# A change to a kernel

A Trainium2 kernel in Tile for eight cores. Each change is traced through the code before it is run; then its result is given, and at the end why.

## The inputs

From the reference program:

~~~python
D_MODEL = 1024
BATCH = 1
SEQ = 2048
DEPTH = 1
GRID_W = 64
EPS = 1e-6
D_MIX = D_MODEL
NA_HEAD_DIM = 64
NA_WIDTH = D_MIX // 2
NA_HEADS = NA_WIDTH // NA_HEAD_DIM
NA_KH = 8
NA_KW = 16
DN_HEAD_DIM = 128
DN_WIDTH = D_MIX - NA_WIDTH
DN_HEADS = DN_WIDTH // DN_HEAD_DIM
DN_CONV = 5
DN_CHUNK = 64
IN_SIZES = (NA_WIDTH,) * 4 + (DN_WIDTH,) * 4 + (DN_HEADS,) * 4
D_IN = sum(IN_SIZES)
kernel_name = 'hymba_natten_gdn_encoder'
_drawn_inputs = setup_float32
def setup_float32(seed: int = 0) -> dict:
    key = jax.random.key(0)
    ks = jax.random.split(key, 12)
    f32 = jnp.float32
    x = jax.random.normal(ks[0], (BATCH, SEQ, D_MODEL), f32)
    norm_w = 1.0 + 0.02 * jax.random.normal(ks[1], (DEPTH, D_MODEL), f32)
    w_in = jax.random.normal(ks[2], (DEPTH, D_MODEL, D_IN), f32) * D_MODEL ** -0.5
    qk_gain_q = 1.0 + 0.02 * jax.random.normal(ks[3], (DEPTH, NA_HEAD_DIM), f32)
    qk_gain_k = 1.0 + 0.02 * jax.random.normal(ks[4], (DEPTH, NA_HEAD_DIM), f32)
    rpb = 0.02 * jax.random.normal(ks[5], (DEPTH, NA_HEADS, 2 * NA_KH - 1, 2 * NA_KW - 1), f32)
    conv_w = jax.random.normal(ks[6], (DEPTH, DN_CONV, 3 * DN_WIDTH), f32) * DN_CONV ** -0.5
    a_log = jnp.log(jax.random.uniform(ks[7], (DEPTH, 2, DN_HEADS), f32, 1.0, 16.0))
    u = jax.random.uniform(ks[8], (DEPTH, 2, DN_HEADS), f32)
    dt = jnp.exp(u * (jnp.log(0.1) - jnp.log(0.001)) + jnp.log(0.001))
    dt_bias = dt + jnp.log(-jnp.expm1(-dt))
    dn_norm_w = 1.0 + 0.02 * jax.random.normal(ks[9], (DEPTH, DN_HEAD_DIM), f32)
    w_out = jax.random.normal(ks[10], (DEPTH, D_MIX, D_MODEL), f32) * D_MIX ** -0.5
    return {'x': x, 'norm_w': norm_w, 'w_in': w_in, 'qk_gain_q': qk_gain_q, 'qk_gain_k': qk_gain_k,
            'rpb': rpb, 'conv_w': conv_w, 'a_log': a_log, 'dt_bias': dt_bias,
            'dn_norm_w': dn_norm_w, 'w_out': w_out}
def setup_float32(seed=0):
    import zlib
    import numpy as np
    out = dict(_drawn_inputs(seed))
    spreads = {}
    factors = {'norm_w': 4.299, 'qk_gain_q': 8.0, 'qk_gain_k': 8.0, 'rpb': 121.18, 'dn_norm_w': 20.246}
    for name, (base, spread) in spreads.items():
        noise = np.random.default_rng([zlib.crc32(name.encode()), seed]).standard_normal(out[name].shape)
        drawn = base * np.exp(spread * noise) if base else spread * noise
        out[name] = __import__('jax').numpy.asarray(drawn.astype(out[name].dtype))
    for name, factor in factors.items():
        out[name] = (out[name] * factor).astype(out[name].dtype)
    return out
def setup_inputs():
    return {k: jnp.asarray(v).astype(jnp.bfloat16) for k, v in setup_float32(0).items()}
~~~

## The kernel

This version passes the check below. Parts that the changes do not touch are left out, as marked.

~~~python
import numpy as np
import concourse.bass as bass
from concourse.replica_groups import CoreAddress, get_dma_mask_from_physical, logical_to_physical_core_id
from concourse import mybir
F32 = mybir.dt.float32
BF = mybir.dt.bfloat16
ACT = mybir.ActivationFunctionType
ALU = mybir.AluOpType
AX = mybir.AxisListType
EPS = 1e-6
NEG = -1.0e9
def input_shard_spec():
    return {}
def _bf(a):
    import ml_dtypes
    return np.ascontiguousarray(a.astype(ml_dtypes.bfloat16))
def _consts():
    i = np.arange(128)
    eye = np.eye(128, dtype=np.float32)
    rev = eye[::-1]
    q = np.arange(64)
    per = []
# ... lines 23 to 28 left out
        cs = np.clip(q - 8 + t, 0, 48)
# ... lines 30 to 37 left out
    per = np.stack(per)
# ... lines 39 to 52 left out
    ni32 = np.tile(-np.concatenate([np.eye(32)] * 4, 0), (1, 8))
    ni64 = np.tile(-np.concatenate([np.eye(64)] * 2, 0), (1, 8))
# ... lines 55 to 61 left out
def kernel(tc, ins, outs):
    nc = tc.nc
    V, A, G, T, SP = nc.vector, nc.scalar, nc.gpsimd, nc.tensor, nc.sync
    out = outs[0][0]
    pid = nc.partition_id()
# ... lines 67 to 75 left out
        def __init__(self, eng):
            self.eng = eng
        def __getattr__(self, name):
            f = getattr(self.eng, name)
            return lambda *a, **k: pin(f(*a, **k))
    V_, A_, G_, T_ = Pinned(V), Pinned(A), Pinned(G), Pinned(T)
    from contextlib import ExitStack, nullcontext
    def queued():
        last = next((i for i in reversed(nc.cur_bb.bb.instructions) if i.engine == mybir.EngineType.Pool), None)
        return tc.issue_after(last) if last is not None else nullcontext()
    st = ExitStack()
    with st:
        E = st.enter_context
        cp = E(tc.tile_pool(name="cp", bufs=1))
        wp = E(tc.tile_pool(name="wp", bufs=1))
        tp = E(tc.tile_pool(name="tp", bufs=2))
        op = E(tc.tile_pool(name="op", bufs=1))
        dp = E(tc.tile_pool(name="dp", bufs=1, space=bass.MemoryType.DRAM))
        PS = bass.MemoryType.PSUM
        pp = E(tc.tile_pool(name="pp", bufs=2, space=PS))
        pav = E(tc.tile_pool(name="pav", bufs=1, space=PS))
        gd = E(tc.tile_pool(name="gd", bufs=4, space=PS))
        ppt = E(tc.tile_pool(name="ppt", bufs=1, space=PS))
        early = ExitStack()
        ep = early.enter_context(tc.tile_pool(name="ep", bufs=1))
        KB = 1024
        per = cp.tile([128, 340], BF, name="per")
        A.dma_start(out=per[:], in_=c_per[bass.ds(t, 1)].rearrange("o p c -> (o p) c"))
        PT, TAP, CM, ID = per[:, 0:128], per[:, 128:144], per[:, 144:208], per[:, 208:336]
        xn = []
        for i in range(10):
            xn.append(op.tile([128, 1024], BF, name="x%d" % i, offset=2 * KB * i))
        def loadx(i):
            SP.dma_start(out=xn[i][:], in_=ins["x"][0][bass.ds(128 * i + t * (1920 - 256 * i), 128), :])
        W = ep.tile([128, 8, 1040], BF, name="W")
        wv = ins["w_in"][0].rearrange("(k p) c -> p k c", p=128)
        CO = {4: 0, 5: 128, 6: 256, 2: 400, 3: 528, 7: 656, 0: 784, 1: 912}
        def loadw(j):
            SP.dma_start(out=W[:, :, CO[j]:CO[j] + 128], in_=wv[:, :, bass.ds(hg * 128 + j * 512, 128)])
        nw = cp.tile([128, 8], BF, name="nw")
        A.dma_start(out=nw[:], in_=ins["norm_w"][0].rearrange("(k p) -> p k", p=128), allow_slow_non_contiguous=True)
        cwn = cp.tile([5, 3, 128], BF, name="cwn")
        G.dma_start(out=cwn[:], in_=ins["conv_w"][0].rearrange("k (j c) -> k j c", j=3)[:, :, bass.ds(hg * 128, 128)])
        gab = cp.tile([128, 2, 8], BF, name="gab")
        G.dma_start(out=gab[:, 0, :], in_=ins["a_log"][0].rearrange("d h -> (d h)").partition_broadcast(128))
        G.dma_start(out=gab[:, 1, :], in_=ins["dt_bias"][0].rearrange("d h -> (d h)").partition_broadcast(128))
# ... lines 122 to 130 left out
        SP.dma_start(out=W[:, :, 384:400], in_=wv[:, :, 4096:4112])
        fc = cp.tile([128, 256], F32, name="fc")
        SP.dma_start(out=fc[:], in_=c_f[:])
        sh = cp.tile([128, sh_np.shape[1]], BF, name="sh")
        SP.dma_start(out=sh[:], in_=c_sh[:])
# ... lines 136 to 139 left out
        OFFD, BLK = sh[:, 128:256], sh[:, 256:384]
        CUMB = [sh[:, 1856:1984], sh[:, 1984:2112]]
# ... lines 142 to 144 left out
        CUM = [fc[:, 0:128], fc[:, 128:256]]
        AMASK = [sh[:, 1600:1728], sh[:, 1728:1856]]
        A.preload_act_table_set("natural_log_exp_and_others")
        epsc = cp.tile([128, 1], F32, name="epsc")
        mh = cp.tile([128, 16], F32, name="mh")
        G_.memset(mh[:], -0.5)
        G_.memset(epsc[:], EPS)
        idle = ep.tile([128, 512], BF, name="idle")
        V_.memset(idle[:], 0.0)
        spin = ppt.tile([128, 512], F32, name="spin", tag="pt")
        def spins(n):
            for _ in range(n):
                T_.matmul(spin[:], lhsT=idle[:, 0:128], rhs=idle[:], start=True, stop=True)
        spins(10)
        nwf = cp.tile([128, 8], F32, name="nwf")
        V_.tensor_copy(nwf[:], nw[:])
        gq = cp.tile([128, 2], BF, name="gq")
# ... lines 162 to 164 left out
        dnw = cp.tile([128, 128], BF, name="dnw")
        SP.dma_start(out=dnw[:], in_=ins["dn_norm_w"][0].partition_broadcast(128))
        rp = cp.tile([2, 465], BF, name="rp")
        SP.dma_start(out=rp[:], in_=ins["rpb"][0][bass.ds(hg * 2, 2)].rearrange("h a b -> h (a b)"))
        tt = cp.tile([2, 2], F32, name="tt")
        HM = cp.tile([128, 2], F32, name="HM")
        gqf = cp.tile([128, 2], F32, name="gqf")
        ones = cp.tile([128, 2], BF, name="ones")
        gaf = cp.tile([128, 4], F32, name="gaf")
        xT = ep.tile([128, 8, 1280], BF, name="xT")
        g16 = wp.tile([128, 8, 16], F32, name="g16")
        pre = ep.tile([128, 3, 1028], BF, name="pre")
        cw = cp.tile([128, 16], F32, name="cw")
        CD = ep.tile([128, 15, 128], BF, name="CD")
        gsel = cp.tile([128, 2, 2, 8], F32, name="gsel")
        gg = cp.tile([128, 2, 8], F32, name="gg")
        t1 = cp.tile([128, 2, 8], F32, name="t1")
        t2 = cp.tile([128, 2, 8], F32, name="t2")
        beta = cp.tile([128, 2, 8], F32, name="beta")
        Gp = cp.tile([128, 2, 8], F32, name="Gp")
        nGp = cp.tile([128, 2, 8], F32, name="nGp")
        tot = cp.tile([128, 2, 8], F32, name="tot")
        ghl = cp.tile([128, 3, 2, 8], BF, name="ghl")
        gr = cp.tile([128, 2, 8], F32, name="gr")
        dec = wp.tile([128, 16, 2, 128], BF, name="dec")
        eG = cp.tile([128, 2, 8], F32, name="eG")
        eT = cp.tile([128, 2, 8], F32, name="eT")
        eL = cp.tile([128, 2, 8], F32, name="eL")
        eLb = cp.tile([128, 2, 8], BF, name="eLb")
        eGb = cp.tile([128, 2, 8], BF, name="eGb")
        dq = wp.tile([128, 2, 8, 128], BF, name="dq")
        vt = wp.tile([128, 10, 2, 65], BF, name="vt")
        rpt = cp.tile([2, 15, 128], BF, name="rpt")
        SS, RS, XS, PX, PD = {}, {}, {}, {}, {}
        def sumsq(i):
            junk = ep.tile([128, 1024], BF, name="junk")
            ss = ep.tile([128, 1], F32, name="ss", bufs=4)
            A_.activation(junk[:], xn[i][:], ACT.Square, scale=1.0 / 32, accum_out=ss[:])
            RS[i] = ep.tile([128, 1], F32, name="rs", bufs=4)
            G_.tensor_scalar(RS[i][:], ss[:], EPS, None, ALU.add)
            G_.tensor_tensor(RS[i][:], RS[i][:], mh[:, 0:1], ALU.pow)
        def scale_x(i):
            XS[i] = ep.tile([128, 1024], BF, name="xs", bufs=2)
            V_.tensor_scalar(XS[i][:], xn[i][:], RS[i][:, 0:1], None, ALU.mult)
        def turn_x(i):
            PX[i] = pp.tile([128, 8, 128], BF, name="px", tag="pp")
            for k in range(8):
                T_.transpose(PX[i][:, k, :], XS[i][:, k * 128:k * 128 + 128], PT)
        def keep_x(i):
            V_.tensor_copy(xT[:, :, i * 128:i * 128 + 128], PX[i][:])
        def scale_w(eng, c0, c1):
            for k in range(8):
                eng.tensor_scalar(W[:, k, c0:c1], W[:, k, c0:c1], nwf[:, k:k + 1], None, ALU.mult)
        def diag(eng, js):
            for j in js:
                if eng is A_:
                    A_.activation(CD[:, j, :], ID, ACT.Copy, scale=cw[:, j:j + 1])
                else:
                    eng.tensor_scalar(CD[:, j, :], ID, cw[:, j:j + 1], None, ALU.mult)
        def dn_mms(j, g):
            PD[j, g] = gd.tile([128, 512], F32, name="pdn", tag="gd")
            for k in range(8):
                T_.matmul(PD[j, g][:], lhsT=W[:, k, j * 128:j * 128 + 128], rhs=xT[:, k, g * 512:g * 512 + 512], start=(k == 0), stop=(k == 7))
        def dn_keep(j, g, eng=None):
            (V_.tensor_copy if eng is V_ else A_.copy)(pre[:, j, 2 + g * 512:2 + g * 512 + 512], PD[j, g][:])
        def gate_mms(i):
            for k in range(8):
                T_.matmul(pg16[:, i, :], lhsT=xT[:, k, i * 128:i * 128 + 128], rhs=W[:, k, 384:400], start=(k == 0), stop=(k == 7))
        def U(d, c):
            return (c // 4) * 8 + d * 4 + c % 4
        def decay_mms(g, d):
            pg = gd.tile([128, 4, 128], F32, name="pg", tag="gd")
            T_.matmul(pg[:], lhsT=ID, rhs=AMASK[d].unsqueeze(1).to_broadcast([128, 4, 128]), start=True, stop=True)
            for c in range(4):
                for w in range(3):
                    T_.matmul(pg[:, c, :], lhsT=ghl[:, w, d, g * 4 + c:g * 4 + c + 1].to_broadcast([128, 128]), rhs=CUMB[d], start=False, stop=True, skip_group_check=True)
            V_.tensor_copy(tot[:, d, g * 4:g * 4 + 4].unsqueeze(2), pg[:, :, (127 if d == 0 else 0):(128 if d == 0 else 1)])
            for c in range(4):
                A_.activation(dec[:, U(d, g * 4 + c), 0, :], pg[:, c, :], ACT.Exp, bias=nGp[:, d, g * 4 + c:g * 4 + c + 1])
        pcw = gd.tile([128, 16], F32, name="pcw", tag="gd")
# ... lines 245 to 281 left out
        pg16 = pav.tile([128, 8, 16], F32, name="pg16", tag="av")
# ... lines 283 to 314 left out
        gp = pav.tile([128, 16], F32, name="gp", tag="av")
# ... lines 316 to 338 left out
        ph = pav.tile([128, 3, 2], F32, name="ph", tag="av")
# ... lines 340 to 351 left out
        sT = wp.tile([128, 3, 1024], BF, name="sT")
        s2 = ep.tile([128, 2, 1024], BF, name="s2")
        pns = cp.tile([128, 2, 8], F32, name="pns")
        eqn = cp.tile([128, 8], F32, name="eqn")
        rk2 = cp.tile([128, 8], F32, name="rk2")
        rk = cp.tile([128, 8], F32, name="rk")
        bh = cp.tile([128, 2, 8], BF, name="bh")
        bv = cp.tile([128, 2, 8], BF, name="bv")
        nbe = cp.tile([128, 2, 8], BF, name="nbe")
        db_ = wp.tile([128, 16, 128], BF, name="db_")
        def conv(j, g):
            sl = slice(g * 512, g * 512 + 512)
            p = gd.tile([128, 512], F32, name="pcv", tag="gd")
            for k in range(5):
                T_.matmul(p[:], lhsT=CD[:, j * 5 + k, :], rhs=pre[:, j, g * 512 + k:g * 512 + k + 512], start=(k == 0), stop=(k == 4))
            A_.activation(sT[:, j, sl], p[:], ACT.Silu)
            if j == 1:
                V_.tensor_tensor(s2[:, j, sl], sT[:, j, sl], sT[:, j, sl], ALU.mult)
            elif j == 0:
                G_.tensor_tensor(s2[:, j, sl], sT[:, j, sl], sT[:, j, sl], ALU.mult)
        def norms(j, g):
            cs = slice(g * 4, g * 4 + 4)
            pn = pav.tile([128, 4], F32, name="pn", tag="av")
# ... lines 375 to 389 left out
        def offd(g):
            cs = slice(g * 4, g * 4 + 4)
            for d in range(2):
                u0 = U(d, g * 4)
                pb = gd.tile([128, 512], F32, name="pb", tag="gd")
                T_.matmul(pb[:], lhsT=OFFD, rhs=db_[:, u0:u0 + 4, :].rearrange("p a b -> p (a b)"), start=True, stop=True)
                V_.tensor_tensor(dec[:, u0:u0 + 4, 1, :], pb[:].rearrange("p (a b) -> p a b", a=4), dec[:, u0:u0 + 4, 0, :], ALU.mult)
            for d in range(2):
                V_.scalar_tensor_tensor(nbe[:, d, cs], bh[:, d, cs], -1.0, eG[:, d, cs], ALU.mult, ALU.mult)
        AQ = op.tile([128, 16, 2, 128], BF, name="AQ", offset=0)
        UW = op.tile([128, 16, 256], BF, name="UW", offset=8 * KB)
        Z7 = op.tile([128, 16, 128], BF, name="Z7", offset=16 * KB)
        IN = wp.tile([128, 16, 2, 128], BF, name="IN")
        KD = wp.tile([128, 16, 128], BF, name="KD")
        ready = [0]
        def local(g):
            us = slice(g * 8, g * 8 + 8)
            R = tp.tile([128, 8, 256], BF, name="R")
            qn = tp.tile([128, 4, 3, 128], BF, name="qn")
            for c2 in range(2):
                pk = gd.tile([128, 2, 2, 128], F32, name="pk", tag="gd")
# ... lines 411 to 417 left out
            for c2 in range(2):
                pt = gd.tile([128, 2, 3, 128], BF, name="pt", tag="gd")
# ... lines 420 to 425 left out
            NT = lambda u: IN[:, g * 8 + u, 1, :]
            XZ = None
            def rhs_part(i):
                cs = slice(g * 4, g * 4 + 4)
                for d in range(2):
                    ul = slice(d * 4, d * 4 + 4)
                    gu = slice(g * 8 + d * 4, g * 8 + d * 4 + 4)
                    br = lambda a: a[:, d, cs].unsqueeze(2).to_broadcast([128, 4, 128])
                    if i == 0:
                        G_.tensor_tensor(R[:, ul, 0:128], qn[:, :, 2, :], br(bv), ALU.mult)
                    elif i == 2:
                        V_.tensor_tensor(R[:, ul, 128:256], qn[:, :, 1, :], br(nbe), ALU.mult)
                    elif i == 1:
                        G_.tensor_tensor(KD[:, gu, :], qn[:, :, 1, :], br(eLb), ALU.mult)
            px = gd.tile([128, 8, 32], F32, name="px2", tag="gd")
            for lv in range(5):
                pe = gd.tile([128, 8, 32], F32, name="pe", tag="gd") if lv else px
# ... lines 443 to 449 left out
                Ee = tp.tile([128, 8, 32], BF, name="Ee", bufs=3)
# ... lines 451 to 454 left out
                if lv == 0:
                    X = Ee
                    px = gd.tile([128, 8, 32], F32, name="px2", tag="gd")
                    T_.matmul(px[:].rearrange("p a b -> p (a b)"), lhsT=ID, rhs=X[:].rearrange("p a b -> p (a b)"), start=True, stop=True)
                else:
# ... lines 460 to 463 left out
                    if not last:
                        X = tp.tile([128, 8, 32], BF, name="X", bufs=3)
                        A_.copy(X[:], px[:])
                if not last:
                    Z = tp.tile([128, 8, 32], BF, name="Z", bufs=3)
                    V_.transpose(Z[:].rearrange("p a b -> p (a b)"), X[:].rearrange("p a b -> p (a b)"))
                else:
                    XZ = tp.tile([128, 2, 8, 64], BF, name="XZ64")
# ... lines 472 to 480 left out
            pe = gd.tile([128, 8, 64], F32, name="pe6", tag="gd")
# ... lines 482 to 486 left out
            E6 = tp.tile([128, 8, 64], BF, name="E6")
            V_.tensor_tensor(E6[:].rearrange("p (d u) c -> p d u c", d=2), pe[:].rearrange("p (d u) c -> p d u c", d=2),
                            M64.unsqueeze(2).to_broadcast([128, 2, 4, 64]), ALU.mult)
            XZ6 = tp.tile([128, 2, 8, 64], BF, name="XZ6")
            yield
            for w in range(2):
                pw = gd.tile([128, 8, 64], F32, name="pw", tag="gd")
# ... lines 494 to 506 left out
            p7 = gd.tile([128, 4, 64], F32, name="p7", tag="gd")
# ... lines 508 to 510 left out
            T7 = tp.tile([128, 4, 64], BF, name="T7")
            V_.tensor_copy(T7[:], p7[:])
            yield
            p8 = gd.tile([128, 4, 64], F32, name="p8", tag="gd")
# ... lines 515 to 520 left out
            for d in range(2):
                pus = []
                for u2 in (2 * d, 2 * d + 1):
                    pu = gd.tile([128, 2, 256], F32, name="pu", tag="gd")
# ... lines 525 to 534 left out
                for u2 in (2 * d, 2 * d + 1):
                    pa = gd.tile([128, 2, 2, 128], F32, name="pa", tag="gd")
# ... lines 537 to 551 left out
        zs = wp.tile([128, 8, 256], BF, name="zs")
        Vd = dp.tile([1280, 130], BF, name="Vd")
        POST = []
        def natural(i):
            n = 384 if i < 8 else 128
            p = pp.tile([128, 512], F32, name="pnat", tag="pp")
# ... lines 558 to 561 left out
            def post():
                V_.tensor_copy(vt[:, i, :, 0:64], p[:, 0:128].rearrange("p (h d) -> p h d", h=2))
                if i < 8:
                    A_.activation(zs[:, i, :], p[:, 128:384], ACT.Silu)
                    G_.tensor_tensor(zs[:, i, 128:256], zs[:, i, 128:256], dnw[:], ALU.mult)
                SP.dma_start(out=Vd[i * 128:i * 128 + 128, :], in_=vt[:, i].rearrange("p h d -> p (h d)"))
                if i == 7:
                    A_.preload_act_table_set("natural_log_exp_and_others")
            POST.append(post)
        qT = wp.tile([128, 1024], BF, name="qT")
        kT = wp.tile([128, 1280], BF, name="kT")
        def qk(dst, c0, gi, s0, n, late=False):
            p = gd.tile([128, 512], F32, name="pqk", tag="gd") if late else pp.tile([128, 512], F32, name="pqk", tag="pp")
# ... lines 575 to 578 left out
            sq = tp.tile([128, 512], BF, name="sq")
            A_.activation(sq[:, 0:n], p[:, 0:n], ACT.Square)
            def post():
                pm = gd.tile([128, 512], F32, name="pm", tag="gd") if late else pav.tile([128, 512], F32, name="pm", tag="av")
                T_.matmul(pm[:, 0:n], lhsT=BLK, rhs=sq[:, 0:n], start=True, stop=True)
                rr = ep.tile([128, 512], F32, name="rr", bufs=1)
                A_.activation(rr[:, 0:n], pm[:, 0:n], ACT.Ln, bias=epsc[:])
                A_.activation(rr[:, 0:n], rr[:, 0:n], ACT.Exp, scale=-0.5)
                POST.append(lambda: V_.scalar_tensor_tensor(dst[:, s0:s0 + n], p[:, 0:n], gqf[:, gi:gi + 1], rr[:, 0:n], ALU.mult, ALU.mult))
            POST.append(post)
        def drain():
            now = POST[:]
            del POST[:]
            for f in now:
                f()
# ... lines 594 to 597 left out
        def filler():
            drain()
            if cur[0] is None:
                cur[0] = next(units, None)
                if cur[0] is None:
                    return False
            if next(cur[0], "end") == "end":
                cur[0] = None
            return True
        Sb = wp.tile([128, 2, 9, 128], BF, name="Sb")
        Sf = wp.tile([128, 128], F32, name="Sf")
        Sd = wp.tile([128, 128], F32, name="Sd")
        def asc(c):
            u = U(0, c)
            ps = gd.tile([128, 128], F32, name="ps", tag="gd")
            T_.matmul(ps[:], lhsT=KD[:, u, :], rhs=UW[:, u, 0:128], start=True, stop=(c == 0))
            if c == 0:
                V_.tensor_copy(Sb[:, 0, 1, :], ps[:])
                V_.tensor_copy(Sf[:], ps[:])
            else:
                T_.matmul(ps[:], lhsT=AQ[:, u, 0, :], rhs=Sb[:, 0, c, :], start=False, stop=True)
                V_.scalar_tensor_tensor(Sb[:, 0, c + 1, :], Sf[:], eT[:, 0, c:c + 1], ps[:], ALU.mult, ALU.add)
                V_.scalar_tensor_tensor(Sf[:], Sf[:], eT[:, 0, c:c + 1], ps[:], ALU.mult, ALU.add)
        rpa = rp[:]
        rpf = cp.tile([2, 15, 31], F32, name="rpf")
        Bd = dp.tile([2, 15 * 128], BF, name="Bd")
        Be = wp.tile([128, 15, 64], BF, name="Be")
        Br = ep.tile([128, 15, 64], BF, name="Br")
        Bi = wp.tile([128, 8, 64], BF, name="Bi")
# ... lines 627 to 646 left out
        Sx = wp.tile([128, 8, 128], F32, name="Sx")
        def share():
            with tc.collective(replica_groups=[list(range(8))], shared_outs=[Sx[:]], sems=1) as cc_:
                (r,) = cc_.sems
                n = cc_.remote_dma_broadcast_einops(Sx[:], Sf[:], remote_sem=r, repeat="R p f -> S p R f")
                cc_.wait_inc(r, n, acquire=[Sx[:]])
        def climb():
            nonlocal scan
            if scan < ready[0]:
                asc(scan)
                scan += 1
                if scan == 8:
                    share()
# ... lines 660 to 682 left out
        Ve = wp.tile([128, 9, 130], BF, name="Ve")
        Vo = wp.tile([128, 9, 130], BF, name="Vo")
        kS = wp.tile([128, 1216], BF, name="kS")
        mm, tr = T_.matmul, T_.transpose
        partner = (pid + 4) % 8
        AT, extra, late = {}, {}, {}
        rows = [2 * pr + par for pr in range(7, -1, -1) for par in range(2)]
        SB, Pt, PTs = {}, {}, {}
        def na_score(i):
            lr = rows[i]
            edge = lr < 4
            bias = Be[:, 7 - lr:15 - lr, :] if edge else Bi[:]
            sc = pp.tile([128, 512], F32, name="sc", tag="pp")
            k0 = 0 if edge else (lr - 4) * 64
            ksrc = kT if edge else kS
            for h in range(2):
                hs = slice(64 * h, 64 * h + 64)
                mm(sc[hs, :], lhsT=qT[hs, lr * 64:lr * 64 + 64], rhs=ksrc[hs, k0:k0 + 512], start=True, stop=True, tile_position=(64 * h, 64 * h), skip_group_check=True)
            nm = tp.tile([128, 1], F32, name="nm", bufs=4)
            sb = tp.tile([128, 512], F32, name="sb")
            V_.tensor_tensor_reduce(sb[:], sc[:], bias.rearrange("p a b -> p (a b)"), -1.0, 3.0e38, ALU.add, ALU.min, nm[:])
            SB[i] = sb, nm
        def na_exp(i):
            Pt[i] = tp.tile([128, 512], BF, name="P", bufs=3)
            A_.activation(Pt[i][:], SB[i][0][:], ACT.Exp, bias=SB[i][1][:], scale=-1.0)
        def na_turn(i):
            pv = ppv[i % 2]
            for kb in range(4):
                tr(pv[:, kb, :], Pt[i][:, kb * 128:kb * 128 + 128], ID)
            PTs[i] = tp.tile([128, 4, 128], BF, name="PTt", bufs=3)
            (V_.tensor_copy if i % 2 == 0 and i > 7 else A_.copy)(PTs[i][:], pv[:])
        def na_value(i):
            lr, par, pr = rows[i], i % 2, rows[i] // 2
            av = avv
            for h in range(2):
                for kb in range(4):
                    if lr < 4:
                        vsrc = vt[:, kb, h, :]
                    elif lr % 2 == 0:
                        vsrc = Ve[:, (lr - 4) // 2 + kb, h * 65:h * 65 + 65]
                    else:
                        vsrc = Vo[:, (lr - 5) // 2 + kb, h * 65:h * 65 + 65]
                    mm(av[64 * par:64 * par + 64, h, :], lhsT=PTs[i][:, kb, h * 64:h * 64 + 64], rhs=vsrc, start=(kb == 0), stop=(kb == 3), tile_position=(0, 64 * par), skip_group_check=True)
            if par == 1:
                ri = tp.tile([128, 2], F32, name="ri")
                V_.reciprocal(ri[:].unsqueeze(2), av[:, :, 64:65])
                q, e = (0, pr - 4) if pr >= 4 else (2 - pr // 2, pr % 2)
                if pr in (7, 3, 1):
                    AT[q] = tp.tile([128, 4, 128], BF, name="at")
                for h in range(2):
                    V_.scalar_tensor_tensor(AT[q][:, e, h * 64:h * 64 + 64], av[:, h, 0:64], ri[:, h:h + 1], zs[:, pr, h * 64:h * 64 + 64], ALU.mult, ALU.mult)
        def na_step(i):
            if i + 3 < 16:
                na_score(i + 3)
            if 0 <= i + 2 < 16:
                na_exp(i + 2)
            for f, *ar in extra.get(i, []):
                f(*ar)
            if 0 <= i + 1 < 16:
                na_turn(i + 1)
            if i >= 0:
                na_value(i)
            for f, *ar in late.get(i, []):
                f(*ar)
# ... lines 747 to 760 left out
        SP.dma_start(out=kS[:], in_=kT[:, bass.ds(64 * t, 1216)])
        SP.dma_start(out=Ve[:], in_=Vd[bass.ds(64 * t, 1152), :].rearrange("(i p) c -> p i c", p=128))
        SP.dma_start(out=Vo[:], in_=Vd[bass.ds(64 * t + 64, 1152), :].rearrange("(i p) c -> p i c", p=128))
        while scan < 8:
            climb()
        ppv = [ppt.tile([128, 4, 128], BF, name="ppT0", tag="pt"), gd.tile([128, 4, 128], BF, name="ppT1", tag="gd")]
        avv = pav.tile([128, 2, 65], F32, name="av", tag="av")
# ... lines 768 to 775 left out
        def desc(c):
            u = U(1, c)
            if c == 7:
                V_.tensor_copy(Sb[:, 1, 7:8, :], Sx[:, bass.ds(partner, 1), :])
                V_.tensor_copy(Sd[:].unsqueeze(1), Sx[:, bass.ds(partner, 1), :])
            ps = gd.tile([128, 128], F32, name="ps", tag="gd")
            mm(ps[:], lhsT=KD[:, u, :], rhs=UW[:, u, 0:128], start=True, stop=False)
            mm(ps[:], lhsT=AQ[:, u, 0, :], rhs=Sb[:, 1, c, :], start=False, stop=True)
            V_.scalar_tensor_tensor(Sd[:], Sd[:], eT[:, 1, c:c + 1], ps[:], ALU.mult, ALU.add)
            G_.tensor_copy(Sb[:, 1, c - 1, :], Sd[:])
# ... lines 786 to 790 left out
        yp = E(tc.tile_pool(name="yp", bufs=1))
        WO = yp.tile([128, 8, 1024], BF, name="WO")
        lo_t, hi_t = [512, 256, 0], [1408, 1664, 1920]
        xr = yp.tile([128, 2, 1024], BF, name="xr")
        snd = {k: yp.tile([128, 8, 64 if k in "0ab" else 32], BF, name="snd" + k) for k in "012ab"}
        rcv = {k: yp.tile([128, 8, 64 if k in "0ab" else 32], BF, name="rcv" + k) for k in "012ab"}
        ya = {k: yp.tile([128, 8, 256 if k[0] == 2 else 512], BF, name="ya%d%d" % k) for k in ((0, 0), (0, 1), (1, 0), (2, 0), (2, 1))}
        def ready_for(*ks):
            for k in ks:
                G_.memset((rcv if isinstance(k, str) else ya)[k][:, 1:2, 0:2], 0.0)
        ready_for("a", "0", "b")
        mark = dp.tile([128, 1], F32, name="mark")
        def load_out():
            SP.dma_start(out=mark[:], in_=Sd[:, 0:1], allow_slow_non_contiguous=True)
            pin(SP.dma_start(out=WO[:], in_=ins["w_out"][0].rearrange("(k p) c -> p k c", p=128)))
            X_ = ins["x"][0]
            SP.dma_start(out=xr[0:64, 0, :], in_=X_[bass.ds(pid * 64 + lo_t[0], 64), :])
            SP.dma_start(out=xr[64:128, 0, :], in_=X_[bass.ds(hi_t[0] - (pid // 2) * 128 + (pid % 2) * 64, 64), :])
            for q in (1, 2):
                for nh in range(2):
                    cs = slice(nh * 512, nh * 512 + 512)
                    dst = lambda w: xr[64 * nh + 32 * w:64 * nh + 32 * w + 32, 1, q * 512 - 512:q * 512]
                    SP.dma_start(out=dst(0), in_=X_[bass.ds(pid * 32 + lo_t[q], 32), cs])
                    SP.dma_start(out=dst(1), in_=X_[bass.ds(hi_t[q] - (pid // 4) * 128 + (pid % 4) * 32, 32), cs])
        PO, OS, OR, PY = {}, {}, {}, {}
        def dn_mm(c):
            pc, e = (0 if c >= 4 else 1), c % 4
            if e == 3:
                PO[pc] = gd.tile([128, 4, 128], F32, name="po", tag="gd")
                OS[pc] = tp.tile([128, 4], F32, name="os_")
# ... lines 821 to 827 left out
            oj = tp.tile([128, 128], BF, name="oj")
            A_.activation(oj[:], po[:, e, :], ACT.Square, accum_out=os_[:, e:e + 1])
        def dn_rms(pc):
            OR[pc] = tp.tile([128, 4], F32, name="orr")
            V_.scalar_tensor_tensor(OR[pc][:], OS[pc][:], 1.0 / 128, eqn[:, 4 - 4 * pc:8 - 4 * pc], ALU.mult, ALU.add)
            G.tensor_tensor(OR[pc][:], OR[pc][:], mh[:, 0:4], ALU.pow)
        def dn_norm(pc):
            on = tp.tile([128, 4, 128], BF, name="on")
            for e in range(4):
                V_.scalar_tensor_tensor(on[:, e, :], PO[pc][:, e, :], OR[pc][:, e:e + 1], zs[:, 4 - 4 * pc + e, 128:256], ALU.mult, ALU.mult)
            PO[pc] = on
        def dn_send(pc):
            pt = gd.tile([128, 4, 128], BF, name="pto", tag="gd")
            for e in range(4):
                tr(pt[:, e, :], PO[pc][:, e, :], PT)
            if pc == 0:
                A_.copy(snd["a"][:], pt[:].rearrange("p c (s f) -> p (c s) f", s=2))
            else:
                A_.copy(snd["b"][:].rearrange("p d (q f) -> p q d f", q=2), pt[:].rearrange("p (q c) (s f) -> p q (c s) f", q=2, s=4))
            exchange("ab"[pc])
        def na_send(q):
            n = 2 if q else 4
            pt = pp.tile([128, 4, 128], BF, name="pta", tag="pp")
            for e in range(n):
                tr(pt[:, e, :], AT[q][:, e, :], PT)
            (V_.tensor_copy if q == 2 else A_.copy)(snd["%d" % q][:], pt[:, 0:n].rearrange("p c (s f) -> p (c s) f", s=8 // n))
            exchange("%d" % q)
        def exchange(k):
            with queued(), tc.collective(replica_groups=[list(range(8))], shared_outs=[rcv[k][:]], sems=1, stream="exchange" + k) as cc_:
                (r,) = cc_.sems
                n = cc_.remote_dma_broadcast_einops(rcv[k][:], snd[k][:], remote_sem=r, rearrange="R P S F -> S P R F")
                cc_.wait_inc(r, n, acquire=[rcv[k][:]])
        def project(q, a, nh=0, part=None):
            c0, n = (0, 512) if part is None else (256 * part, 256)
            if a == 1:
                PY[q, nh] = gd.tile([128, 512], F32, name="py", tag="gd")
                res = xr[:, 0, nh * 512:nh * 512 + 512] if q == 0 else xr[:, 1, q * 512 - 512:q * 512]
                mm(PY[q, nh][:], lhsT=ID, rhs=res, start=True, stop=False, skip_group_check=True)
            p = PY[q, nh]
            for h in range(4):
                if q == 0:
                    for w in range(2):
                        mm(p[64 * w:64 * w + 64, :], lhsT=rcv["a" if a else "0"][:, 4 * w + h, :], rhs=WO[:, a * 4 + h, nh * 512:nh * 512 + 512], start=False, stop=(a == 0 and h == 3), tile_position=(0, 64 * w), skip_group_check=True)
                else:
                    for m in range(2):
                        for w in range(2):
                            o = 64 * m + 32 * w
                            l = rcv["b"][:, 4 * w + h, (2 - q) * 32:(2 - q) * 32 + 32] if a else rcv["%d" % q][:, 4 * w + h, :]
                            mm(p[o:o + 32, c0:c0 + n], lhsT=l, rhs=WO[:, a * 4 + h, m * 512 + c0:m * 512 + c0 + n], start=False, stop=(a == 0 and h == 3), tile_position=(0, o), skip_group_check=True)
        def gather(q, nh=0):
            y = ya[q, nh]
            src = PY[q, nh][:] if q < 2 else PY[q, 0][:, nh * 256:nh * 256 + 256]
            n = src.shape[1]
            k = n * 9 // 16
            V_.tensor_copy(y[:, 0, 0:k], src[:, 0:k])
            A_.copy(y[:, 0, k:n], src[:, k:n])
            with queued(), tc.collective(replica_groups=[list(range(8))], shared_outs=[y[:, 1:8]], sems=1, stream="gather%d%d" % (q, nh)) as cc_:
                (r,) = cc_.sems
                for arm in tc.SwitchCoreId([mybir.EngineType.Pool], n=128):
                    rank = arm.logical % 8
                    me = logical_to_physical_core_id(arm.logical, 0)
                    base = arm.logical - rank
                    root = logical_to_physical_core_id(base, 0)
                    if rank == 0:
                        cc_.wait_entry_barrier(synchronizes=[y[:, 1:8]])
                        n = sum(bin(get_dma_mask_from_physical(logical_to_physical_core_id(base + j, 0), root)).count("1") for j in range(1, 8))
                        cc_.wait_inc(r, n, acquire=[y[:, 1:8]])
                    else:
                        to = CoreAddress.from_physical(root)
                        cc_.remote_dma(y[:, rank, :], y[:, 0, :], remote_sem=r, pid=to.pnc, routing_id=to.rid,
                                       dma_engine_mask=get_dma_mask_from_physical(me, root))
        def warm(n):
            p = gd.tile([128, 512], F32, name="warm", tag="gd")
            for _ in range(n):
                mm(p[:], lhsT=ID, rhs=WO[:, 0, 0:512], start=True, stop=True)
        extra.update({
            2: [(dn_mm, 7), (desc, 5), (ready_for, "1", "2", (0, 0)), (dn_mm, 6)], 3: [(dn_mm, 5), (desc, 4), (load_out,), (dn_mm, 4)],
            4: [(dn_rms, 0), (desc, 3), (dn_mm, 3)], 5: [(dn_norm, 0), (desc, 2), (dn_mm, 2)], 6: [(desc, 1), (dn_send, 0), (dn_mm, 1)],
            7: [(dn_mm, 0), (dn_rms, 1)], 8: [(na_send, 0), (ready_for, (0, 1), (1, 0))], 9: [(dn_norm, 1), (project, 0, 1, 0)], 10: [(dn_send, 1), (project, 0, 1, 1)],
            11: [(ready_for, (2, 0), (2, 1)), (project, 0, 0, 0), (gather, 0, 0)], 12: [(na_send, 1), (project, 0, 0, 1), (gather, 0, 1)],
            13: [(project, 1, 1)], 14: [(project, 2, 1)],
# ... lines 909 to 911 left out
        na_send(2)
        project(1, 0)
        gather(1)
        for h in range(2):
            project(2, 0, 0, h)
            gather(2, h)
        for k in tc.Switch({mybir.EngineType.SP: pid_sp}, n=8):
            if k > 0:
                continue
            for nh in range(2):
                y = ya[0, nh]
                cs = slice(nh * 512, nh * 512 + 512)
                SP.dma_start(out=out[lo_t[0]:lo_t[0] + 512, cs].rearrange("(r p) c -> p r c", p=64), in_=y[0:64])
                for b in range(2):
                    o0 = out[hi_t[0] + 64 * b:hi_t[0] + 64 * b + 64, cs]
                    hi = bass.AP(o0.tensor, o0.offset, [[1024, 64], [-128 * 1024, 4], [1, 512]])
                    SP.dma_start(out=hi, in_=y[64:128].rearrange("p (a b) c -> p a b c", b=2)[:, :, b, :])
            for q, part, n in ((1, 0, 512), (2, 0, 256), (2, 1, 256)):
                for nh in range(2):
                    y = ya[q, part][64 * nh:64 * nh + 64]
                    cs = slice(nh * 512 + part * 256, nh * 512 + part * 256 + n)
# ... lines 933 to 937 left out
~~~

## The check

Each version is built for the chip and then run in the instruction-level simulator with its race detector on. The run must end, and the outputs must be finite and agree with the reference within bounds. A version can fail by a data race, a semaphore race, a deadlock, NaN or inf, wrong values, a read of memory that it has not written, or a refusal by the build. The simulator fills memory that was never written with NaN and refuses most reads of bytes that still belong to an earlier tile. Tile gives a tile its slot at its first write; tiles of one tag take their slots in the order in which the code first writes them, while other ready work may be reordered; a deadlock over slots is found when the kernel is built. The race detector takes semaphore waits and drains, with what follows from them, as order. Queue order serves between TensorE's matmuls and transposes, except in the row-tile case below; on another engine it does not order a compute instruction's write after an earlier compute instruction's read, whatever the distance. It also counts as data races, when nothing orders them, two engines on one PSUM bank and 32-partition quadrant, reads included; two matmuls from different row tiles of one tiling mode into one bank and quadrant; and two Pool instructions in which different Q7 cores both read or both write the same 16 partitions, the cores being counted from each operand's start partition. A wait on an engine's compute instruction covers its earlier compute instructions. Most reads of SBUF or PSUM bytes last written under another tensor's name are refused, padding included.

## Change 1, to the kernel above

~~~diff
--- before.py
+++ after.py
@@ -709,28 +709,30 @@
             pv = ppv[i % 2]
             for kb in range(4):
                 tr(pv[:, kb, :], Pt[i][:, kb * 128:kb * 128 + 128], ID)
-            PTs[i] = tp.tile([128, 4, 128], BF, name="PTt", bufs=3)
+            PTs[i] = tp.tile([128, 4, 128], BF, name="PTt", bufs=4)
             (V_.tensor_copy if i % 2 == 0 and i > 7 else A_.copy)(PTs[i][:], pv[:])
         def na_value(i):
-            lr, par, pr = rows[i], i % 2, rows[i] // 2
-            av = avv
+            if i % 2 == 0:
+                return
+            pr, av = rows[i] // 2, avv
             for h in range(2):
                 for kb in range(4):
-                    if lr < 4:
-                        vsrc = vt[:, kb, h, :]
-                    elif lr % 2 == 0:
-                        vsrc = Ve[:, (lr - 4) // 2 + kb, h * 65:h * 65 + 65]
-                    else:
-                        vsrc = Vo[:, (lr - 5) // 2 + kb, h * 65:h * 65 + 65]
-                    mm(av[64 * par:64 * par + 64, h, :], lhsT=PTs[i][:, kb, h * 64:h * 64 + 64], rhs=vsrc, start=(kb == 0), stop=(kb == 3), tile_position=(0, 64 * par), skip_group_check=True)
-            if par == 1:
-                ri = tp.tile([128, 2], F32, name="ri")
-                V_.reciprocal(ri[:].unsqueeze(2), av[:, :, 64:65])
-                q, e = (0, pr - 4) if pr >= 4 else (2 - pr // 2, pr % 2)
-                if pr in (7, 3, 1):
-                    AT[q] = tp.tile([128, 4, 128], BF, name="at")
-                for h in range(2):
-                    V_.scalar_tensor_tensor(AT[q][:, e, h * 64:h * 64 + 64], av[:, h, 0:64], ri[:, h:h + 1], zs[:, pr, h * 64:h * 64 + 64], ALU.mult, ALU.mult)
+                    for par in range(2):
+                        lr = rows[i - 1 + par]
+                        if lr < 4:
+                            vsrc = vt[:, kb, h, :]
+                        elif lr % 2 == 0:
+                            vsrc = Ve[:, (lr - 4) // 2 + kb, h * 65:h * 65 + 65]
+                        else:
+                            vsrc = Vo[:, (lr - 5) // 2 + kb, h * 65:h * 65 + 65]
+                        mm(av[64 * par:64 * par + 64, h, :], lhsT=PTs[i - 1 + par][:, kb, h * 64:h * 64 + 64], rhs=vsrc, start=(kb == 0), stop=(kb == 3), tile_position=(0, 64 * par), skip_group_check=True)
+            ri = tp.tile([128, 2], F32, name="ri")
+            V_.reciprocal(ri[:].unsqueeze(2), av[:, :, 64:65])
+            q, e = (7 - pr) // 2, pr % 2
+            if e == 1:
+                AT[q] = tp.tile([128, 2, 128], BF, name="at")
+            for h in range(2):
+                V_.scalar_tensor_tensor(AT[q][:, e, h * 64:h * 64 + 64], av[:, h, 0:64], ri[:, h:h + 1], zs[:, pr, h * 64:h * 64 + 64], ALU.mult, ALU.mult)
         def na_step(i):
             if i + 3 < 16:
                 na_score(i + 3)
@@ -790,26 +792,24 @@
         early.close()
         yp = E(tc.tile_pool(name="yp", bufs=1))
         WO = yp.tile([128, 8, 1024], BF, name="WO")
-        lo_t, hi_t = [512, 256, 0], [1408, 1664, 1920]
-        xr = yp.tile([128, 2, 1024], BF, name="xr")
-        snd = {k: yp.tile([128, 8, 64 if k in "0ab" else 32], BF, name="snd" + k) for k in "012ab"}
-        rcv = {k: yp.tile([128, 8, 64 if k in "0ab" else 32], BF, name="rcv" + k) for k in "012ab"}
-        ya = {k: yp.tile([128, 8, 256 if k[0] == 2 else 512], BF, name="ya%d%d" % k) for k in ((0, 0), (0, 1), (1, 0), (2, 0), (2, 1))}
+        lo_t, hi_t = [768, 512, 256, 0], [1152, 1408, 1664, 1920]
+        xr = yp.tile([128, 4, 512], BF, name="xr")
+        snd = {k: yp.tile([128, 8, 64 if k in "ab" else 32], BF, name="snd" + k) for k in "0123ab"}
+        rcv = {k: yp.tile([128, 8, 64 if k in "ab" else 32], BF, name="rcv" + k) for k in "0123ab"}
+        ya = {k: yp.tile([128, 8, 256 if k[0] == 3 else 512], BF, name="ya%d%d" % k) for k in ((0, 0), (1, 0), (2, 0), (3, 0), (3, 1))}
         def ready_for(*ks):
             for k in ks:
                 G_.memset((rcv if isinstance(k, str) else ya)[k][:, 1:2, 0:2], 0.0)
-        ready_for("a", "0", "b")
+        ready_for("0", "a", "1")
         mark = dp.tile([128, 1], F32, name="mark")
         def load_out():
             SP.dma_start(out=mark[:], in_=Sd[:, 0:1], allow_slow_non_contiguous=True)
             pin(SP.dma_start(out=WO[:], in_=ins["w_out"][0].rearrange("(k p) c -> p k c", p=128)))
             X_ = ins["x"][0]
-            SP.dma_start(out=xr[0:64, 0, :], in_=X_[bass.ds(pid * 64 + lo_t[0], 64), :])
-            SP.dma_start(out=xr[64:128, 0, :], in_=X_[bass.ds(hi_t[0] - (pid // 2) * 128 + (pid % 2) * 64, 64), :])
-            for q in (1, 2):
+            for q in range(4):
                 for nh in range(2):
                     cs = slice(nh * 512, nh * 512 + 512)
-                    dst = lambda w: xr[64 * nh + 32 * w:64 * nh + 32 * w + 32, 1, q * 512 - 512:q * 512]
+                    dst = lambda w: xr[64 * nh + 32 * w:64 * nh + 32 * w + 32, q, :]
                     SP.dma_start(out=dst(0), in_=X_[bass.ds(pid * 32 + lo_t[q], 32), cs])
                     SP.dma_start(out=dst(1), in_=X_[bass.ds(hi_t[q] - (pid // 4) * 128 + (pid % 4) * 32, 32), cs])
         PO, OS, OR, PY = {}, {}, {}, {}
@@ -830,57 +830,49 @@
         def dn_rms(pc):
             OR[pc] = tp.tile([128, 4], F32, name="orr")
             V_.scalar_tensor_tensor(OR[pc][:], OS[pc][:], 1.0 / 128, eqn[:, 4 - 4 * pc:8 - 4 * pc], ALU.mult, ALU.add)
-            G.tensor_tensor(OR[pc][:], OR[pc][:], mh[:, 0:4], ALU.pow)
-        def dn_norm(pc):
-            on = tp.tile([128, 4, 128], BF, name="on")
-            for e in range(4):
-                V_.scalar_tensor_tensor(on[:, e, :], PO[pc][:, e, :], OR[pc][:, e:e + 1], zs[:, 4 - 4 * pc + e, 128:256], ALU.mult, ALU.mult)
-            PO[pc] = on
+            G_.tensor_tensor(OR[pc][:], OR[pc][:], mh[:, 0:4], ALU.pow)
+            on = tp.tile([128, 4, 128], BF, name="on", bufs=1)
+            V_.tensor_tensor(on[:], PO[pc][:], zs[:, 4 - 4 * pc:8 - 4 * pc, 128:256], ALU.mult)
+            PO[pc] = tp.tile([128, 4, 128], BF, name="on2", bufs=1)
+            G_.tensor_tensor(PO[pc][:], on[:], OR[pc][:].unsqueeze(2).to_broadcast([128, 4, 128]), ALU.mult)
         def dn_send(pc):
             pt = gd.tile([128, 4, 128], BF, name="pto", tag="gd")
             for e in range(4):
                 tr(pt[:, e, :], PO[pc][:, e, :], PT)
-            if pc == 0:
-                A_.copy(snd["a"][:], pt[:].rearrange("p c (s f) -> p (c s) f", s=2))
-            else:
-                A_.copy(snd["b"][:].rearrange("p d (q f) -> p q d f", q=2), pt[:].rearrange("p (q c) (s f) -> p q (c s) f", q=2, s=4))
+            A_.copy(snd["ab"[pc]][:].rearrange("p d (q f) -> p q d f", q=2), pt[:].rearrange("p (q c) (s f) -> p q (c s) f", q=2, s=4))
             exchange("ab"[pc])
         def na_send(q):
-            n = 2 if q else 4
-            pt = pp.tile([128, 4, 128], BF, name="pta", tag="pp")
-            for e in range(n):
+            pt = pp.tile([128, 2, 128], BF, name="pta", tag="pp")
+            for e in range(2):
                 tr(pt[:, e, :], AT[q][:, e, :], PT)
-            (V_.tensor_copy if q == 2 else A_.copy)(snd["%d" % q][:], pt[:, 0:n].rearrange("p c (s f) -> p (c s) f", s=8 // n))
+            (V_.tensor_copy if q == 3 else A_.copy)(snd["%d" % q][:], pt[:].rearrange("p c (s f) -> p (c s) f", s=4))
             exchange("%d" % q)
         def exchange(k):
             with queued(), tc.collective(replica_groups=[list(range(8))], shared_outs=[rcv[k][:]], sems=1, stream="exchange" + k) as cc_:
                 (r,) = cc_.sems
                 n = cc_.remote_dma_broadcast_einops(rcv[k][:], snd[k][:], remote_sem=r, rearrange="R P S F -> S P R F")
                 cc_.wait_inc(r, n, acquire=[rcv[k][:]])
-        def project(q, a, nh=0, part=None):
+        def project(q, a, part=None):
             c0, n = (0, 512) if part is None else (256 * part, 256)
             if a == 1:
-                PY[q, nh] = gd.tile([128, 512], F32, name="py", tag="gd")
-                res = xr[:, 0, nh * 512:nh * 512 + 512] if q == 0 else xr[:, 1, q * 512 - 512:q * 512]
-                mm(PY[q, nh][:], lhsT=ID, rhs=res, start=True, stop=False, skip_group_check=True)
-            p = PY[q, nh]
+                PY[q] = gd.tile([128, 512], F32, name="py", tag="gd")
+                if q == 3:
+                    mm(PY[q][:], lhsT=ID, rhs=xr[:, q, :], start=True, stop=False, skip_group_check=True)
+            p = PY[q]
             for h in range(4):
-                if q == 0:
+                for m in range(2):
                     for w in range(2):
-                        mm(p[64 * w:64 * w + 64, :], lhsT=rcv["a" if a else "0"][:, 4 * w + h, :], rhs=WO[:, a * 4 + h, nh * 512:nh * 512 + 512], start=False, stop=(a == 0 and h == 3), tile_position=(0, 64 * w), skip_group_check=True)
-                else:
-                    for m in range(2):
-                        for w in range(2):
-                            o = 64 * m + 32 * w
-                            l = rcv["b"][:, 4 * w + h, (2 - q) * 32:(2 - q) * 32 + 32] if a else rcv["%d" % q][:, 4 * w + h, :]
-                            mm(p[o:o + 32, c0:c0 + n], lhsT=l, rhs=WO[:, a * 4 + h, m * 512 + c0:m * 512 + c0 + n], start=False, stop=(a == 0 and h == 3), tile_position=(0, o), skip_group_check=True)
+                        o = 64 * m + 32 * w
+                        l = rcv["ab"[q // 2]][:, 4 * w + h, (1 - q % 2) * 32:(1 - q % 2) * 32 + 32] if a else rcv["%d" % q][:, 4 * w + h, :]
+                        mm(p[o:o + 32, c0:c0 + n], lhsT=l, rhs=WO[:, a * 4 + h, m * 512 + c0:m * 512 + c0 + n], start=(a == 1 and h == 0 and q < 3), stop=(a == 0 and h == 3), tile_position=(0, o), skip_group_check=True)
         def gather(q, nh=0):
             y = ya[q, nh]
-            src = PY[q, nh][:] if q < 2 else PY[q, 0][:, nh * 256:nh * 256 + 256]
-            n = src.shape[1]
-            k = n * 9 // 16
-            V_.tensor_copy(y[:, 0, 0:k], src[:, 0:k])
-            A_.copy(y[:, 0, k:n], src[:, k:n])
+            if q < 3:
+                V_.tensor_tensor(y[:, 0, :], PY[q][:], xr[:, q, :], ALU.add)
+            else:
+                c0 = nh * 256
+                V_.tensor_copy(y[:, 0, 0:144], PY[q][:, c0:c0 + 144])
+                A_.copy(y[:, 0, 144:256], PY[q][:, c0 + 144:c0 + 256])
             with queued(), tc.collective(replica_groups=[list(range(8))], shared_outs=[y[:, 1:8]], sems=1, stream="gather%d%d" % (q, nh)) as cc_:
                 (r,) = cc_.sems
                 for arm in tc.SwitchCoreId([mybir.EngineType.Pool], n=128):
@@ -896,37 +888,24 @@
                         to = CoreAddress.from_physical(root)
                         cc_.remote_dma(y[:, rank, :], y[:, 0, :], remote_sem=r, pid=to.pnc, routing_id=to.rid,
                                        dma_engine_mask=get_dma_mask_from_physical(me, root))
-        def warm(n):
-            p = gd.tile([128, 512], F32, name="warm", tag="gd")
-            for _ in range(n):
-                mm(p[:], lhsT=ID, rhs=WO[:, 0, 0:512], start=True, stop=True)
         extra.update({
-            2: [(dn_mm, 7), (desc, 5), (ready_for, "1", "2", (0, 0)), (dn_mm, 6)], 3: [(dn_mm, 5), (desc, 4), (load_out,), (dn_mm, 4)],
-            4: [(dn_rms, 0), (desc, 3), (dn_mm, 3)], 5: [(dn_norm, 0), (desc, 2), (dn_mm, 2)], 6: [(desc, 1), (dn_send, 0), (dn_mm, 1)],
-            7: [(dn_mm, 0), (dn_rms, 1)], 8: [(na_send, 0), (ready_for, (0, 1), (1, 0))], 9: [(dn_norm, 1), (project, 0, 1, 0)], 10: [(dn_send, 1), (project, 0, 1, 1)],
-            11: [(ready_for, (2, 0), (2, 1)), (project, 0, 0, 0), (gather, 0, 0)], 12: [(na_send, 1), (project, 0, 0, 1), (gather, 0, 1)],
-            13: [(project, 1, 1)], 14: [(project, 2, 1)],
+            2: [(dn_mm, 7), (desc, 5), (ready_for, "b", "2", (0, 0)), (dn_mm, 6)], 3: [(dn_mm, 5), (desc, 4), (load_out,), (dn_mm, 4)],
+            4: [(desc, 3), (dn_rms, 0), (na_send, 0), (dn_mm, 3)], 5: [(desc, 2), (dn_mm, 2)], 6: [(desc, 1), (dn_send, 0), (dn_mm, 1)],
+            7: [(dn_mm, 0), (dn_rms, 1), (ready_for, (1, 0), "3")], 8: [(na_send, 1), (project, 0, 1)], 9: [(dn_send, 1), (project, 0, 0), (gather, 0)],
+            10: [(ready_for, (2, 0), (3, 0)), (project, 1, 1)], 11: [(project, 1, 0), (gather, 1)],
+            12: [(na_send, 2), (ready_for, (3, 1))], 13: [(project, 2, 1)], 14: [(project, 2, 0), (gather, 2)],
         })
         for i in range(2, 16):
             na_step(i)
-        na_send(2)
-        project(1, 0)
-        gather(1)
+        na_send(3)
+        project(3, 1)
         for h in range(2):
-            project(2, 0, 0, h)
-            gather(2, h)
+            project(3, 0, h)
+            gather(3, h)
         for k in tc.Switch({mybir.EngineType.SP: pid_sp}, n=8):
             if k > 0:
                 continue
-            for nh in range(2):
-                y = ya[0, nh]
-                cs = slice(nh * 512, nh * 512 + 512)
-                SP.dma_start(out=out[lo_t[0]:lo_t[0] + 512, cs].rearrange("(r p) c -> p r c", p=64), in_=y[0:64])
-                for b in range(2):
-                    o0 = out[hi_t[0] + 64 * b:hi_t[0] + 64 * b + 64, cs]
-                    hi = bass.AP(o0.tensor, o0.offset, [[1024, 64], [-128 * 1024, 4], [1, 512]])
-                    SP.dma_start(out=hi, in_=y[64:128].rearrange("p (a b) c -> p a b c", b=2)[:, :, b, :])
-            for q, part, n in ((1, 0, 512), (2, 0, 256), (2, 1, 256)):
+            for q, part, n in ((0, 0, 512), (1, 0, 512), (2, 0, 512), (3, 0, 256), (3, 1, 256)):
                 for nh in range(2):
                     y = ya[q, part][64 * nh:64 * nh + 64]
                     cs = slice(nh * 512 + part * 256, nh * 512 + part * 256 + n)
~~~

### Trace

1. The hunks in order.
- `PTt` goes from 3 to 4 bufs. `na_value` returns on even `i`, and on odd `i` runs both rows of a pair into `avv`. `AT[q]` becomes `[128, 2, 128]` for four quarters.
- `lo_t`/`hi_t` have four entries and `xr` is `[128, 4, 512]`. `snd`/`rcv` gain key "3" and "0" shrinks to 32. `ya` is re-keyed and the `ready_for` lists change.
- `load_out` loops over four `q`.
- `dn_rms` absorbs `dn_norm`, with new tile `on2`, a Pool multiply, and `G_` for the pow.
- `dn_send` uses one layout for both halves; `na_send` always sends two blocks.
- `project` drops `nh` and the `q == 0` form, and seeds with ID only for `q == 3`. `gather` adds `xr` on the Vector engine for `q < 3`.
- `warm` goes; the schedule and final stores change.

2. `na_value`, accumulation. For `h=0, kb=0` the matmuls are par 0 on partitions 0–63 with `start`, then par 1 on 64–127 with `start`. Does the second `start` clear the first group's bits? The Trainium skill's PSUM page limits a first matmul's clear to the bank times the quadrants it writes: quadrants 0–1 against 2–3. For `h=1` the `start` clears bits over `h=0` columns of the same quadrants, but that group ended at `kb=3`, and only bits are cleared. All are `tile_position=(0, 64 * par)`, so there is one row tile and no row-tile collision.

3. `na_value`, lifetimes. `na_step(i)` runs `na_turn(i + 1)` before `na_value(i)`. At i=3 the live `PTt` tiles are 2, 3 and 4; three slots would hold them, and there are four. Rows: i=2,3 give lr 12 and 13, sources `Ve` at 4+kb and `Vo` at 4+kb. At i=15, lr is 0 and 1, so `vt` serves both. At the next pair, `avv` is rewritten after `reciprocal` and the two multiplies; Tile tracks that write after read.

4. `AT`. pr=7 (i=1): q=0, e=1, the tile is created; pr=6 (i=3): q=0, e=0. `na_send(0)` is in `extra[4]`, after `na_value(3)`. q=1 completes at i=7 and is sent at 8; q=2 at 11, sent at 12; q=3 at 15, sent after the loop. With two default slots, `AT[2]` is first written at i=9, after `na_send(0)` at 4; `AT[3]` at 13 follows the send at 8. No read meets an unwritten half.

5. Token mapping. Tile pr=6 starts at token 768, matching `lo_t[0]`. For the mirrored half, block pr is at 128·(15−pr): pr=6 gives 1152 and pr=7 gives 1024, matching `hi_t[0] - (pid // 4) * 128`. The other entries are 1408, 1664, 1920 for pr=4, 2, 0. In `na_send`, `(c s)` with s=4 gives destination 4c+s, 32 tokens each, matching `pid * 32`.

6. Delta half. `PO[0]` holds c=4..7. `dn_send` puts e=0,1 in slot 0 and e=2,3 in slot 1 of `snd["a"]`. `project` takes `(1 - q % 2) * 32`: q=0 takes slot 1 (blocks 6, 7), q=1 slot 0 (blocks 4, 5); q=2 and q=3 do likewise with "b". This agrees with step 5.

7. `dn_rms`. The Vector multiply has one PSUM input (`PO[pc]`) and one SBUF input (`zs`), which the PSUM page permits. The Pool multiply reads `on` and broadcast `OR[pc]`, both SBUF, so Pool's ban on PSUM is kept. Is the Pool read of `OR` ordered after the Pool pow? Both are Tile-traced, and Tile emits the semaphores for dependencies, same engine included; operands start at partition 0, so each Q7 core keeps its own 16 partitions. The inputs are bf16 and fp32; the skill says the elementwise path computes in fp32 and names no equal-dtype demand for a multiply. Single slots: `on` for pc=1 (step 7) waits for the Pool multiply of step 4, and `on2` waits for `dn_send(0)` of step 6. Both are earlier in code. An extra bf16 rounding is small. `dn_mm` is partly left out.

8. PSUM slots of tag `gd` (four). `ppT1` holds one through `na_turn(15)`. Step 4: `ps`, then `PO[0]` released by the new Vector multiply, then `PO[1]`. Step 6: `ppT1`, `PO[1]`, `ps`, `pto`, four in all. Step 7 releases `PO[1]`. Step 9: `ppT1`, `PY[0]`, `pto`; step 10: `ppT1`, `PY[1]`, with `PY[0]` released by `gather(0)`. Steps 13 and 14 hold `ppT1` and `PY[2]`. No slot waits on later code. Tag `pp`: `pta` at step 4 follows `sc` 7, and takes the slot of `sc` 6 once its reduce has read it.

9. `project` without a seed. For q<3, `start=(a == 1 and h == 0 and q < 3)` fires once for each o = 0, 32, 64, 96, on all 512 columns, since `part` is None. Could one clear another's partial? Each is a different quadrant, so it cannot. Then h=1..3 and a=0 accumulate. For q=3 the ID matmul starts 128×512, and no later matmul has `start`. All row tiles are 0.

10. `gather`. `V_.tensor_tensor(y[:, 0, :], PY[q][:], xr[:, q, :])` has one PSUM input. `xr` is filled in step 3 for every q: nh and w cover partitions 0–127, and `dst(w)` places column half nh at 64·nh, the same place as o = 64m+32w. For q=3 the Vector and Scalar copies share a bank; Tile serializes two engines on one bank of one tensor. The same tracking orders `project(3, 0, 1)` against them. Columns 0:144 and 144:256 cover each half.

11. Readiness and waits. Claims: "0", "a", "1" at the start; "b", "2", (0,0) at 2; (1,0), "3" at 7; (2,0), (3,0) at 10; (3,1) at 12. Uses: exchange "0" at 4, "a" 6, "1" 8, "b" 9, "2" 12, "3" at the end; gathers at 9, 11, 14, and two at the end. Every claim precedes its use. Could Pool waits form a cycle over cores? Root's `gather(0)` waits for sends at peers' step 9, which need exchanges "0", "a" and "b" that root issued earlier in its own code; exchange "2" is needed only from step 14. Each wait points to earlier code on every core. Each collective has its own stream name and one semaphore, 11 instead of 10, against the 256 on the core, of which some are reserved.

12. First reads: `project(0, 1)` at 8 reads `rcv["a"]` (6); `project(0, 0)` at 9 reads "0" (4); `project(2, 1)` at 13 reads "b" (9); `project(2, 0)` at 14 reads "2" (12). Each is covered by `wait_inc(..., acquire=...)`.

13. Space: `snd` and `rcv` are 2·1024 + 4·512 = 4096 bytes each, as before; `ya` is 3·8 + 2·4 = 32 KiB, as before; `xr` stays 4 KiB. In `tp`, `PTt` adds 1 KiB, `at` loses 1 KiB, and `on` plus `on2` equal the old two slots. No growth.

14. Removed names and stores. `dn_norm` and `warm` have no remaining caller in the printed schedule. Final stores use the 32-row form for all q, with `ya[q, part]` existing for every listed pair; that form's store lines are partly left out, but their loop variables are unchanged.

15. No fault is met. The riskiest new access is the seedless accumulation in `project`, closed by the per-quadrant `start` at o = 0, 32, 64, 96; next is the Pool multiply with mixed dtypes, for which no prohibition was found. The forecast is that the version passes.

Verdict before the run: it passes the check (chance of passing: 84 in 100).

### Result

The version passed the check.

## Why change 1 passed

A near version was refused by the build:

~~~text
ValueError: Not enough space for pool "ep" with 61.15625 kb per partition, max_allocated=0 in MemoryType.SB. There was 59.59375 kb per partition left
Pool allocated at kernel.py:123
~~~

From that version to this one:

~~~diff
--- before.py
+++ after.py
@@ -832,7 +832,7 @@
             V_.scalar_tensor_tensor(OR[pc][:], OS[pc][:], 1.0 / 128, eqn[:, 4 - 4 * pc:8 - 4 * pc], ALU.mult, ALU.add)
             G_.tensor_tensor(OR[pc][:], OR[pc][:], mh[:, 0:4], ALU.pow)
-            on = tp.tile([128, 4, 128], BF, name="on")
+            on = tp.tile([128, 4, 128], BF, name="on", bufs=1)
             V_.tensor_tensor(on[:], PO[pc][:], zs[:, 4 - 4 * pc:8 - 4 * pc, 128:256], ALU.mult)
-            PO[pc] = tp.tile([128, 4, 128], BF, name="on2")
+            PO[pc] = tp.tile([128, 4, 128], BF, name="on2", bufs=1)
             G_.tensor_tensor(PO[pc][:], on[:], OR[pc][:].unsqueeze(2).to_broadcast([128, 4, 128]), ALU.mult)
         def dn_send(pc):
~~~

The tightest place is SBUF space. `ep` and `tp` are open together until `early.close()`, so growth in `tp` leaves less room for `ep`. The added `on2` tile is such growth: a `[128, 4, 128]` BF tile takes 4·128·2 = 1024 bytes per partition, and `tp` defaults to `bufs=2`.

The near version gave `on` and `on2` two slots each, 4 KiB, where `on` in the kernel before change 1 took 2 KiB. The build refused it: `ep` needed 61.15625 KiB, 59.59375 KiB was left, and so 1.5625 KiB was missing. The two versions differ only in `name="on", bufs=1` and `name="on2", bufs=1`, which return 2 KiB. That leaves 61.59375 KiB, a margin of 0.4375 KiB (448 bytes). The rule comes from the message.

One slot each does not stall. `on` of `dn_rms(1)`, in step 7, needs only the Pool multiply of step 4 to be done, and `on2` needs only the transposes of `dn_send(0)` in step 6. All of that is earlier in the code.

The unseeded accumulation in `project` holds because each `start` matmul writes its own quadrant, o = 0, 32, 64, 96. The PSUM page limits the clear to the bank and the quadrants written.

On a chip. No chip run of this version is shown, and a pass in the simulator leaves that open.

The trace in hindsight. Step 13 decided the space question: "`on` plus `on2` equal the old two slots", 2·1024 bytes both times. Step 7 showed that the single slots cannot stall. Step 13 did not name `ep` as the pool that would be refused, nor the margin.

Step 11 is false three times. It has root's `gather(0)` wait for the peers' sends among the Pool waits, but `cc_.wait_inc` by default holds no engine: later accesses of `y[:, 1:8]`, here the final stores, wait for that count. It also says "Each collective has its own stream name" with "11 instead of 10": `share` gives no `stream=`, and with it the printed collectives are 12 instead of 11.

The result settles step 7's doubt over mixed dtypes on Pool for the build and simulator. Steps 7 and 14 rested partly on left-out lines.

To carry over. When a change splits one tile into two in a pool open beside a nearly full one, multiply each new tile's bytes by its `bufs`, the pool default included, and check that a cut to one slot leaves the earlier reader ahead of the next writer in the code.
